# A change to a kernel

A Trainium2 kernel in Tile. Each change is traced through the code before it is run; then its result is given, and at the end why.

## The reference

~~~python
import numpy as np
def setup_inputs():
    return {
        "x": np.random.randn(8192, 8192).astype(np.float32),
    }
def reference(x: np.ndarray) -> np.ndarray:
    return np.std(x, axis=1)
import numpy as _np_drawn
_drawn = setup_inputs
def setup_inputs():
    _np_drawn.random.seed(6380020)
    return _drawn()
~~~

## The kernel

This version passes the check below.

~~~python
from contextlib import ExitStack
import concourse.bass as bass
import concourse.tile as tile
from concourse import bass_utils, mybir
from concourse._compat import with_exitstack
FP32 = mybir.dt.float32
ACTF = mybir.ActivationFunctionType
ALU = mybir.AluOpType
@with_exitstack
def kernel_body(
    ctx: ExitStack,
    tc: tile.TileContext,
    x: bass.AP,
    out: bass.AP,
):
    ctx.enter_context(tc.tile_critical())
    std_kernel(ctx, tc.nc, x, out)
def std_kernel(ctx, nc, x, out):
    P = nc.NUM_PARTITIONS
    R, C = x.shape
    N = float(C)
    F = nc.vector.BN_STATS_FMAX
    SD = nc.vector.BN_STATS_DIM
    AX = mybir.AxisListType.X
    TR = 4
    G = (R // P - TR) // 2
    B0 = 2 * (G - 1)
    T0 = 2 * G * P
    xg = x[0:T0, :].rearrange("(g p j) m -> g p (j m)", g=G, p=P, j=2)
    xt_rows = x[T0:R, :].rearrange("(t p) m -> t p m", p=P)
    out_g = out[0:T0].rearrange("(g q) -> g q", q=2 * P)
    out_t = out[T0:R].rearrange("(t p) -> t p", p=P)
    out_l = out[T0:T0 + P].rearrange("(b i) -> b i", b=4)
    ACT_ROW = 3072
    N_D = float(C - ACT_ROW)
    H = C // 2
    pieces = [(3072, 768), (1536, 1024), (1024, 0), (1024, 512), (512, 0), (512, 0), (512, 0)]
    def sb(name, shape, dt=FP32):
        return ctx.enter_context(nc.sbuf_tensor(name, shape, dt))[:]
    def sem(name):
        return ctx.enter_context(nc.semaphore(name))
    NBUF = 3
    buf = [sb(f"x{i}", [P, 2 * C]) for i in range(NBUF)]
    dump = sb("dump", [P, C], mybir.dt.uint8)
    s_all = sb("s_all", [P, 2 * G + TR])
    q_all = sb("q_all", [P, 2 * G + TR])
    half = sb("half", [P, 2])
    agg = sb("agg", [P, 2 * G + TR - 1 - B0, 2])
    ident = sb("ident", [P, P])
    cinv = sb("cinv", [P, 1])
    nd = sb("nd", [P, 1])
    vN = sb("vN", [P, 2 * G])
    m2 = sb("m2", [P, 2 * G])
    u = sb("u", [P, TR])
    w = sb("w", [P, TR])
    t3 = sb("t3", [P, TR - 1])
    warm = sb("warm", [P, 1])
    fin = sb("fin", [P, 33])
    tr = sb("tr", [P, 32])
    std_l = sb("std_l", [P, 32])
    std_t = sb("std_t", [TR - 1, P])
    std_g = sb("std_g", [G, P, 2])
    n_act = sum(1 for _, a in pieces if a)
    n_bn = sum(-(-(n - a) // F) for n, a in pieces)
    tri = sb("tri", [P, 3 * n_act + n_bn * SD])
    q_p = sb("q_p", [P, n_act])
    m_p = sb("m_p", [P, n_act])
    bns = [sb(f"bn{i}", [P, (C - ACT_ROW) // F * SD]) for i in range(2)]
    ps_t = ctx.enter_context(nc.psum_tensor("ps_t", [TR - 1, P], FP32))[:]
    ps_g = ctx.enter_context(nc.psum_tensor("ps_g", [G, 2, P], FP32))[:]
    class Line:
        def __init__(self, eng, name):
            self.eng, self.sem, self.n = eng, sem(name), 0
        def did(self, ins):
            ins.then_inc(self.sem, 1)
            self.n += 1
            return self.n
        def need(self, line, n):
            self.eng.wait_ge(line.sem, n)
    V = Line(nc.vector, "v")
    A = Line(nc.scalar, "a")
    Q = Line(nc.gpsimd, "q")
    T = Line(nc.tensor, "t")
    free, token, row_done, squared = sem("free"), sem("token"), sem("row_done"), sem("squared")
    lane = [sem(f"lane{i}") for i in range(NBUF)]
    NT = 4 + len(pieces)
    tail = [sem(f"tail{i}") for i in range(NT)]
    done_g, done_t, done_l = sem("done_g"), sem("done_t"), sem("done_l")
    def landed(g):
        return lane[g % NBUF], 16 * (g // NBUF + 1)
    xl, xa, xb = (buf[k % NBUF] for k in (G - 1, G, G + 1))
    for eng in (nc.vector, nc.scalar):
        eng.addr_align(128, offset=0, max_nops=0)
    for g in range(G):
        if g >= NBUF:
            nc.sync.wait_ge(free, g - NBUF + 1)
        nc.sync.dma_start(out=buf[g % NBUF], in_=xg[g]).then_inc(lane[g % NBUF], 16)
    nc.sync.wait_ge(free, G - NBUF + 1)
    for i, t in enumerate((1, 2)):
        nc.sync.dma_start(out=xa[:, i * C:(i + 1) * C], in_=xt_rows[t]).then_inc(tail[i], 16)
    nc.sync.wait_ge(free, G - NBUF + 2)
    for h in range(2):
        nc.sync.dma_start(out=xb[:, h * H:(h + 1) * H],
                          in_=xt_rows[3][:, h * H:(h + 1) * H]).then_inc(tail[2 + h], 16)
    c0 = 0
    for i, (n, _) in enumerate(pieces):
        nc.sync.dma_start(out=xb[:, C + c0:C + c0 + n],
                          in_=xt_rows[0][:, c0:c0 + n]).then_inc(tail[4 + i], 16)
        c0 += n
    def q_op(op, *args, **kw):
        Q.need(Q, Q.n)
        return Q.did(op(*args, **kw))
    q_warm = Q.did(nc.gpsimd.memset(warm, 1.0))
    Q.did(nc.gpsimd.memset(ident, 1.0))
    q_op(nc.gpsimd.affine_select, out=ident, in_=ident, compare_op=ALU.is_equal,
                   fill=0.0, base=0, pattern=[[-1, P]], channel_multiplier=1)
    Q.did(nc.gpsimd.memset(cinv, 1.0 / N))
    Q.did(nc.gpsimd.memset(nd, N_D))
    for j, a in enumerate(a for _, a in pieces if a):
        Q.did(nc.gpsimd.memset(tri[:, 3 * j:3 * j + 1], float(a)))
    Q.did(nc.gpsimd.memset(fin, 0.0))
    v_group = []
    for g in range(G - 1):
        nc.vector.wait_ge(*landed(g))
        v_group.append(V.did(nc.vector.reduce_sum(
            out=s_all[:, 2 * g:2 * g + 2],
            in_=buf[g % NBUF].rearrange("p (j m) -> p j m", j=2), axis=AX)))
    def squash(src, n, func, acc, scale=1.0):
        A.need(A, A.n)
        return nc.scalar.activation(out=dump[:, 0:n], in_=src, func=func, scale=scale, accum_out=acc)
    LOOPS = (G - 1) // NBUF
    A.need(Q, q_warm)
    A.did(nc.scalar.activation(out=warm, in_=warm, func=ACTF.Sqrt))
    with nc.scalar.Fori(0, LOOPS * 2 * NBUF, 2 * NBUF) as col:
        for b in range(NBUF):
            nc.scalar.wait_ge(token, 1)
            nc.scalar.nop().then_inc(token, -1)
            for j in range(2):
                squash(buf[b][:, j * C:(j + 1) * C], C, ACTF.Square,
                       q_all[:, bass.ds(col + (2 * b + j), 1)]).then_inc(row_done, 1)
                nc.scalar.wait_ge(row_done, 1)
                nc.scalar.nop().then_inc(row_done, -1)
            nc.scalar.nop().then_inc(squared, 1)
    a_group = {}
    for g in range(LOOPS * NBUF, G - 1):
        nc.scalar.wait_ge(*landed(g))
        for j in range(2):
            a_group[g] = A.did(squash(buf[g % NBUF][:, j * C:(j + 1) * C], C, ACTF.Square,
                                      q_all[:, 2 * g + j:2 * g + j + 1]))
    a_groups = A.n
    for g in range(G - 1):
        if g < LOOPS * NBUF:
            nc.tensor.wait_ge(*landed(g))
            nc.tensor.nop().then_inc(token, 1)
        T.need(V, v_group[g])
        if g in a_group:
            T.need(A, a_group[g])
        else:
            nc.tensor.wait_ge(squared, g + 1)
        nc.tensor.nop().then_inc(free, 1)
    def bn_cols(bn, k, src):
        n = src.shape[1]
        for d0 in range(0, n, F):
            V.did(nc.vector.bn_stats(out=bn[:, k * SD:(k + 1) * SD], in_=src[:, d0:min(n, d0 + F)]))
            k += 1
        return k
    def aggregated(out_ap, bn):
        V.need(V, V.n)
        return V.did(nc.vector.bn_aggr(out=out_ap, in_=bn))
    def shared(r, parts):
        bn = bns[r % 2]
        k = 0
        for i, (src, arrived) in enumerate(parts):
            a = ACT_ROW // len(parts)
            qa, sa = (q_all[:, r:r + 1], s_all[:, r:r + 1]) if i == 0 else (half[:, 1:2], half[:, 0:1])
            nc.scalar.wait_ge(*arrived)
            A.did(squash(src[:, 0:a], a, ACTF.Square, qa))
            A.did(squash(src[:, 0:a], a, ACTF.Copy, sa))
            nc.vector.wait_ge(*arrived)
            k = bn_cols(bn, k, src[:, a:src.shape[1]])
        aggregated(agg[:, r - B0, :], bn)
    def joined(out_ap, r0, r1):
        n = r1 - r0
        ndb = nd.to_broadcast((P, n))
        cb = cinv.to_broadcast((P, n))
        dm, dv = agg[:, r0 - B0:r1 - B0, 0], agg[:, r0 - B0:r1 - B0, 1]
        u_, w_ = u[:, 0:n], w[:, 0:n]
        q_op(nc.gpsimd.tensor_mul, u_, dm, dm)
        q_op(nc.gpsimd.tensor_add, u_, u_, dv)
        q_op(nc.gpsimd.tensor_mul, u_, u_, ndb)
        q_op(nc.gpsimd.tensor_add, u_, u_, q_all[:, r0:r1])
        q_op(nc.gpsimd.tensor_mul, w_, dm, ndb)
        q_op(nc.gpsimd.tensor_add, w_, w_, s_all[:, r0:r1])
        q_op(nc.gpsimd.tensor_mul, w_, w_, w_)
        q_op(nc.gpsimd.tensor_mul, w_, w_, cb)
        return q_op(nc.gpsimd.tensor_sub, out_ap, u_, w_)
    last = landed(G - 1)
    shared(B0, [(xl[:, 0:C], last)])
    shared(B0 + 1, [(xl[:, C:2 * C], last)])
    v_pair, a_pair = V.n, A.n
    shared(2 * G, [(xa[:, 0:C], (tail[0], 16))])
    Q.need(V, v_group[-1])
    Q.need(A, a_groups)
    q_op(nc.gpsimd.tensor_mul, m2[:, 0:B0], s_all[:, 0:B0], s_all[:, 0:B0])
    q_op(nc.gpsimd.tensor_mul, m2[:, 0:B0], m2[:, 0:B0], cinv.to_broadcast((P, B0)))
    q_op(nc.gpsimd.tensor_sub, vN[:, 0:B0], q_all[:, 0:B0], m2[:, 0:B0])
    Q.need(V, v_pair)
    Q.need(A, a_pair)
    q_groups = joined(vN[:, B0:2 * G], B0, 2 * G)
    vg = vN.rearrange("p (g j) -> p g j", j=2)
    T.need(Q, q_groups)
    for j in range(2):
        T.did(nc.tensor.transpose(ps_g[:, j, :], vg[:, :, j], ident))
    shared(2 * G + 1, [(xa[:, C:2 * C], (tail[1], 16))])
    A.need(T, T.n)
    for j in range(2):
        a_std = A.did(nc.scalar.activation(out=std_g[:, :, j], in_=ps_g[:, j, :], func=ACTF.Sqrt,
                                           scale=1.0 / N))
    nc.sync.wait_ge(A.sem, a_std)
    nc.sync.dma_start(out=out_g, in_=std_g.rearrange("g p j -> g (p j)")).then_inc(done_g, 16)
    r = 2 * G + 2
    shared(r, [(xb[:, 0:H], (tail[2], 16)), (xb[:, H:C], (tail[3], 16))])
    v_blocks, a_blocks = V.n, A.n
    c0, k, j = C, 0, 0
    for i, (n, a) in enumerate(pieces):
        src = xb[:, c0:c0 + n]
        if a:
            cnt, mean, m2v = (tri[:, 3 * j + e:3 * j + e + 1] for e in range(3))
            nc.scalar.wait_ge(tail[4 + i], 16)
            A.did(squash(src[:, 0:a], a, ACTF.Copy, mean, scale=1.0 / a))
            A.did(squash(src[:, 0:a], a, ACTF.Square, q_p[:, j:j + 1]))
            if j == 0:
                Q.need(V, v_blocks)
                Q.need(A, a_blocks)
                q_op(nc.gpsimd.tensor_add, s_all[:, r:r + 1], s_all[:, r:r + 1], half[:, 0:1])
                q_op(nc.gpsimd.tensor_add, q_all[:, r:r + 1], q_all[:, r:r + 1], half[:, 1:2])
                T.need(Q, joined(t3, 2 * G, r + 1))
                T.did(nc.tensor.transpose(ps_t, t3, ident))
            Q.need(A, A.n)
            q_op(nc.gpsimd.tensor_mul, m_p[:, j:j + 1], mean, mean)
            q_op(nc.gpsimd.tensor_mul, m_p[:, j:j + 1], m_p[:, j:j + 1], cnt)
            q_op(nc.gpsimd.tensor_sub, m2v, q_p[:, j:j + 1], m_p[:, j:j + 1])
            j += 1
        nc.vector.wait_ge(tail[4 + i], 16)
        k = bn_cols(tri[:, 3 * n_act:], k, src[:, a:n])
        c0 += n
    A.need(T, T.n)
    a_std = A.did(nc.scalar.activation(out=std_t, in_=ps_t, func=ACTF.Sqrt, scale=1.0 / N))
    nc.sync.wait_ge(A.sem, a_std)
    nc.sync.dma_start(out=out_t[1:TR], in_=std_t).then_inc(done_t, 16)
    V.need(Q, Q.n)
    aggregated(fin[:, 0:2], tri)
    V.need(V, V.n)
    v_fin = V.did(nc.vector.transpose(out=tr, in_=fin[:, 1:33]))
    A.need(V, v_fin)
    A.did(nc.scalar.activation(out=std_l, in_=tr, func=ACTF.Sqrt))
    A.need(A, A.n)
    nc.scalar.dma_start(out=out_l, in_=std_l[0:P:32, :]).then_inc(done_l, 16)
    nc.sync.wait_ge(done_g, 16)
    nc.sync.wait_ge(done_t, 16)
    nc.sync.wait_ge(done_l, 16)
_INS = ['x']
_OUTS = [((8192,), 'float32')]
def kernel(**inputs):
    import numpy as _np
    import concourse.bacc as _bacc
    import concourse.tile as _tile
    from concourse import mybir as _mybir
    from concourse.bass_utils import run_bass_kernel_spmd as _run
    nc = _bacc.Bacc("TRN2", target_bir_lowering=False, num_devices=1)
    arrays, args = {}, []
    for name in _INS:
        a = _np.ascontiguousarray(inputs[name])
        if a.dtype.kind in "iu":
            a = a.astype(_np.int64)
        arrays[f"in_{name}_dram"] = a
        args.append(nc.dram_tensor(f"in_{name}_dram", a.shape, _mybir.dt.from_np(a.dtype), kind="ExternalInput").ap())
    for i, (shape, dtype) in enumerate(_OUTS):
        dt = _mybir.dt.from_np(_np.dtype(dtype))
        args.append(nc.dram_tensor(f"out_{i}_dram", shape, dt, kind="ExternalOutput").ap())
    with _tile.TileContext(nc) as tc:
        kernel_body(tc, *args)
    r = _run(nc, [arrays], core_ids=[0])
    got = tuple(r.results[0][f"out_{i}_dram"] for i in range(len(_OUTS)))
    return got[0]
~~~

## The check

Each version is built for the chip and then run in the instruction-level simulator with its race detector on. The run must end, and the outputs must be finite and agree with the reference within bounds. A version can fail by a data race, a semaphore race, a deadlock, NaN or inf, wrong values, a read of memory that it has not written, or a refusal by the build. The simulator fills memory that was never written with NaN and refuses most reads of bytes that still belong to an earlier tile. Tile gives a tile its slot at its first write; tiles of one tag take their slots in the order in which the code first writes them, while other ready work may be reordered; a deadlock over slots is found when the kernel is built.

## Change 1, to the kernel above

~~~diff
--- before.py
+++ after.py
@@ -13,9 +13,8 @@
     x: bass.AP,
     out: bass.AP,
 ):
-    ctx.enter_context(tc.tile_critical())
-    std_kernel(ctx, tc.nc, x, out)
-def std_kernel(ctx, nc, x, out):
+    ctx.enter_context(tc.tile_critical(sync_engine=mybir.EngineType.Pool))
+    nc = tc.nc
     P = nc.NUM_PARTITIONS
     R, C = x.shape
     N = float(C)
@@ -34,7 +33,7 @@
     ACT_ROW = 3072
     N_D = float(C - ACT_ROW)
     H = C // 2
-    pieces = [(3072, 768), (1536, 1024), (1024, 0), (1024, 512), (512, 0), (512, 0), (512, 0)]
+    pieces = [(3072, 768), (1536, 1024), (1024, 0), (1024, 512), (512, 0), (512, 0), (256, 0), (256, 0)]
     def sb(name, shape, dt=FP32):
         return ctx.enter_context(nc.sbuf_tensor(name, shape, dt))[:]
     def sem(name):
@@ -51,8 +50,7 @@
     nd = sb("nd", [P, 1])
     vN = sb("vN", [P, 2 * G])
     m2 = sb("m2", [P, 2 * G])
-    u = sb("u", [P, TR])
-    w = sb("w", [P, TR])
+    u, w, uq, wq = (sb(n, [P, TR]) for n in ("u", "w", "uq", "wq"))
     t3 = sb("t3", [P, TR - 1])
     warm = sb("warm", [P, 1])
     fin = sb("fin", [P, 33])
@@ -87,32 +85,34 @@
     tail = [sem(f"tail{i}") for i in range(NT)]
     done_g, done_t, done_l = sem("done_g"), sem("done_t"), sem("done_l")
     def landed(g):
-        return lane[g % NBUF], 16 * (g // NBUF + 1)
+        return lane[g % NBUF], 16 * (g // NBUF + 1 + (g % NBUF == 0))
     xl, xa, xb = (buf[k % NBUF] for k in (G - 1, G, G + 1))
     for eng in (nc.vector, nc.scalar):
         eng.addr_align(128, offset=0, max_nops=0)
-    for g in range(G):
+    def load(dst, src, s):
+        nc.sync.dma_start(out=dst, in_=src).then_inc(s, 16)
+    load(buf[0][:16], xg[0][:16], lane[0])
+    load(buf[0][16:], xg[0][16:], lane[0])
+    for g in range(1, G):
         if g >= NBUF:
             nc.sync.wait_ge(free, g - NBUF + 1)
-        nc.sync.dma_start(out=buf[g % NBUF], in_=xg[g]).then_inc(lane[g % NBUF], 16)
+        load(buf[g % NBUF], xg[g], lane[g % NBUF])
     nc.sync.wait_ge(free, G - NBUF + 1)
     for i, t in enumerate((1, 2)):
-        nc.sync.dma_start(out=xa[:, i * C:(i + 1) * C], in_=xt_rows[t]).then_inc(tail[i], 16)
+        load(xa[:, i * C:(i + 1) * C], xt_rows[t], tail[i])
     nc.sync.wait_ge(free, G - NBUF + 2)
     for h in range(2):
-        nc.sync.dma_start(out=xb[:, h * H:(h + 1) * H],
-                          in_=xt_rows[3][:, h * H:(h + 1) * H]).then_inc(tail[2 + h], 16)
+        load(xb[:, h * H:(h + 1) * H], xt_rows[3][:, h * H:(h + 1) * H], tail[2 + h])
     c0 = 0
     for i, (n, _) in enumerate(pieces):
-        nc.sync.dma_start(out=xb[:, C + c0:C + c0 + n],
-                          in_=xt_rows[0][:, c0:c0 + n]).then_inc(tail[4 + i], 16)
+        load(xb[:, C + c0:C + c0 + n], xt_rows[0][:, c0:c0 + n], tail[4 + i])
         c0 += n
     def q_op(op, *args, **kw):
         Q.need(Q, Q.n)
         return Q.did(op(*args, **kw))
     q_warm = Q.did(nc.gpsimd.memset(warm, 1.0))
     Q.did(nc.gpsimd.memset(ident, 1.0))
-    q_op(nc.gpsimd.affine_select, out=ident, in_=ident, compare_op=ALU.is_equal,
+    q_ident = q_op(nc.gpsimd.affine_select, out=ident, in_=ident, compare_op=ALU.is_equal,
                    fill=0.0, base=0, pattern=[[-1, P]], channel_multiplier=1)
     Q.did(nc.gpsimd.memset(cinv, 1.0 / N))
     Q.did(nc.gpsimd.memset(nd, N_D))
@@ -184,7 +184,7 @@
         ndb = nd.to_broadcast((P, n))
         cb = cinv.to_broadcast((P, n))
         dm, dv = agg[:, r0 - B0:r1 - B0, 0], agg[:, r0 - B0:r1 - B0, 1]
-        u_, w_ = u[:, 0:n], w[:, 0:n]
+        u_, w_ = uq[:, 0:n], wq[:, 0:n]
         q_op(nc.gpsimd.tensor_mul, u_, dm, dm)
         q_op(nc.gpsimd.tensor_add, u_, u_, dv)
         q_op(nc.gpsimd.tensor_mul, u_, u_, ndb)
@@ -194,21 +194,33 @@
         q_op(nc.gpsimd.tensor_mul, w_, w_, w_)
         q_op(nc.gpsimd.tensor_mul, w_, w_, cb)
         return q_op(nc.gpsimd.tensor_sub, out_ap, u_, w_)
+    def v_op(op, *args, **kw):
+        V.need(V, V.n)
+        return V.did(op(*args, **kw))
     last = landed(G - 1)
+    V.need(A, a_groups)
+    v_op(nc.vector.scalar_tensor_tensor, out=m2[:, 0:B0], in0=s_all[:, 0:B0], scalar=1.0 / N,
+         in1=s_all[:, 0:B0], op0=ALU.mult, op1=ALU.mult)
+    v_op(nc.vector.tensor_sub, vN[:, 0:B0], q_all[:, 0:B0], m2[:, 0:B0])
     shared(B0, [(xl[:, 0:C], last)])
     shared(B0 + 1, [(xl[:, C:2 * C], last)])
-    v_pair, a_pair = V.n, A.n
+    a_pair = A.n
     shared(2 * G, [(xa[:, 0:C], (tail[0], 16))])
-    Q.need(V, v_group[-1])
-    Q.need(A, a_groups)
-    q_op(nc.gpsimd.tensor_mul, m2[:, 0:B0], s_all[:, 0:B0], s_all[:, 0:B0])
-    q_op(nc.gpsimd.tensor_mul, m2[:, 0:B0], m2[:, 0:B0], cinv.to_broadcast((P, B0)))
-    q_op(nc.gpsimd.tensor_sub, vN[:, 0:B0], q_all[:, 0:B0], m2[:, 0:B0])
-    Q.need(V, v_pair)
-    Q.need(A, a_pair)
-    q_groups = joined(vN[:, B0:2 * G], B0, 2 * G)
+    V.need(A, a_pair)
+    dm, dv = agg[:, 0:2, 0], agg[:, 0:2, 1]
+    u_, w_ = u[:, 0:2], w[:, 0:2]
+    v_op(nc.vector.tensor_mul, u_, dm, dm)
+    v_op(nc.vector.tensor_add, u_, u_, dv)
+    v_op(nc.vector.scalar_tensor_tensor, out=u_, in0=u_, scalar=N_D, in1=q_all[:, B0:2 * G],
+         op0=ALU.mult, op1=ALU.add)
+    V.did(nc.vector.scalar_tensor_tensor(out=w_, in0=dm, scalar=N_D, in1=s_all[:, B0:2 * G],
+                                         op0=ALU.mult, op1=ALU.add))
+    v_op(nc.vector.scalar_tensor_tensor, out=w_, in0=w_, scalar=1.0 / N, in1=w_,
+         op0=ALU.mult, op1=ALU.mult)
+    v_groups = v_op(nc.vector.tensor_sub, vN[:, B0:2 * G], u_, w_)
     vg = vN.rearrange("p (g j) -> p g j", j=2)
-    T.need(Q, q_groups)
+    T.need(V, v_groups)
+    T.need(Q, q_ident)
     for j in range(2):
         T.did(nc.tensor.transpose(ps_g[:, j, :], vg[:, :, j], ident))
     shared(2 * G + 1, [(xa[:, C:2 * C], (tail[1], 16))])
@@ -254,8 +266,8 @@
     v_fin = V.did(nc.vector.transpose(out=tr, in_=fin[:, 1:33]))
     A.need(V, v_fin)
     A.did(nc.scalar.activation(out=std_l, in_=tr, func=ACTF.Sqrt))
-    A.need(A, A.n)
-    nc.scalar.dma_start(out=out_l, in_=std_l[0:P:32, :]).then_inc(done_l, 16)
+    nc.sync.wait_ge(A.sem, A.n)
+    nc.sync.dma_start(out=out_l, in_=std_l[0:P:32, :]).then_inc(done_l, 16)
     nc.sync.wait_ge(done_g, 16)
     nc.sync.wait_ge(done_t, 16)
     nc.sync.wait_ge(done_l, 16)
~~~

### Trace

1. Hunks in order.
- a. `tile_critical(sync_engine=mybir.EngineType.Pool)`; the body is inlined.
- b. `pieces`: the last 512 becomes 256+256; touches `n_bn`, `tri`, `NT`, `tail`.
- c. New tiles `uq`, `wq`.
- d. `landed` adds 16 on lane 0; group 0 loads as two DMAs (partitions 0:16, 16:128) on `lane[0]`; `load` helper.
- e. `q_ident` names the `affine_select` count.
- f. `joined` uses `uq`, `wq`.
- g. The group variance moves from GpSimd to VectorE: `m2`, `vN`, `u`, `w`, `agg`, `s_all`, `q_all`; TensorE waits on `v_groups` and `q_ident`.
- h. The `out_l` store moves to the sync queue.

2. Constants. R//P = 64, G = 30, B0 = 58, T0 = 7680, LOOPS = 29//3 = 9, so groups 0..26 are squared in the `Fori` loop and 27, 28 are in `a_group`. `xl` = buf[2], `xa` = buf[0], `xb` = buf[1]. `agg` has 60+4-1-58 = 5 rows. N_D = 5120.

3. Hunk a. The code behind `sync_engine=` is not printed; nothing in the verdict rests on it.

4. Hunk b. The sum is 3072+1536+1024+1024+512+512+256+256 = 8192. `n_bn`, with F = 512: 2304→5, 512→1, 1024→2, 512→1, 512→1, 512→1, 256→1, 256→1 = 13, formerly 12. `bn_cols` writes exactly 13 chunks, so `tri[:, 9:]` is fully written before `bn_aggr`. Does `bn_aggr` cope with a count of 256? The triples carry their count (`tri[:, 3*j]` holds `float(a)`), so each chunk is weighted by its own size. `NT` = 12 and `tail[4+i]` reaches index 11. One more semaphore.

5. Space. buf is 3 × 64 KiB = 196608 bytes, `dump` 8192, total 204800. Small tiles: `ident` 512, `std_t` 512, `std_g` 1024, the rest about 2.2 KiB. That gives roughly 209000 against about 208 KiB = 212992, so under 5 KiB remain. The growth is `uq`, `wq` 16 bytes each and `tri` by SD×4 = 24 bytes; with padding to 32 bytes about 100 bytes. The sum in bytes: s_all 256, q_all 256, half 32, agg 64, cinv 32, nd 32, vN 256, m2 256, four of u 128, t3 32, warm 32, fin 160, tr 128, std_l 128, tri 352, q_p 32, m_p 32, bns 512 = 2720; plus 2048 and 204800 = 209568, below 212992.

6. Hunk d, counts. `landed(0)` = 16×(0+1+1) = 32; both halves increment 16 each, giving 32. `landed(3)` = 48, `landed(27)` = 16×11 = 176: 32 plus nine loads = 176. `landed(1)` = 16, `landed(29)` = lane[2], 160: ten loads. All thresholds are reachable.

7. Can a wait on `lane[0]` be met by mixed increments? The Trainium skill, DMA: Bandwidth & Descriptors, warns that two DMAs in flight on one semaphore can satisfy an intermediate threshold early. Here every waiter (vector, tensor, scalar) uses `landed`, and no wait at 16 exists on lane 0; 32 needs both DMAs whole. The next increment is g = 3, behind `wait_ge(free, 1)`, which TensorE raises after `landed(0)`, `v_group[0]` and `squared ≥ 1`. The vector and tensor waits at 32 are thus both ordered before the third increment. The halves write disjoint partitions; 16 and 112 are both multiples of 16, and an SBUF DMA operand starting at partition 16 takes it from dim 0.

8. Hunk g, first pair. `V.need(A, a_groups)` covers the squares of groups 27, 28 and, through ScalarE's in-loop `row_done` waits, the loop's writes to `q_all[:, 0:54]`; it is the same wait that GpSimd held. `v_op` waits on V.n, covering all 29 `reduce_sum` writes to `s_all[:, 0:58]`, replacing `Q.need(V, v_group[-1])`. The op gives (s/N)·s; `tensor_sub` waits on it and gives q − s²/N. Concurrent ScalarE writes to columns 58, 59 are disjoint. Deadlock? `a_groups` needs only `landed(27)`, `landed(28)`, which need `free` from groups up to 25, raised on earlier vector work. No cycle.

9. Hunk g, pair join. `agg[:, 0:2]` is written by `bn_aggr` in the first two `shared` calls; the first `v_op` waits on V.n, which includes them. `V.need(A, a_pair)` precedes reads of `q_all[:, 58:60]` and `s_all[:, 58:60]`. u = (dm²+dv)·N_D + q. The unguarded `V.did(...out=w_...)` reads `dm` and `s_all`, both ordered by earlier waits on the vector queue, and writes `w_` for the first time; its neighbour before writes `u_`, a different tile, and only reads `u_`, `q_all`. The next `v_op` waits on V.n, covering both. w = (w/N)·w, then vN = u − w, matching `joined`. `u`, `w` are written before their first read. All operands are fp32 SBUF starting at partition 0 with immediate scalars, which VectorE accepts; `dm` has stride 2.

10. `bns` reuse. `shared(60)` uses bns[0], last read by the `bn_aggr` of r = 58. Between them lies `aggregated` of r = 59 with `V.need(V, V.n)`, which covers that read. `shared(61)` writes bns[1], read at r = 59, and is preceded by the new `v_op` waits.

11. Removed GpSimd block. Its waits were `Q.need(V, v_group[-1])`, `Q.need(A, a_groups)`, `Q.need(V, v_pair)`, `Q.need(A, a_pair)` and the `q_op` self-waits. The remaining `joined(t3, 60, 63)` sits behind `Q.need(V, v_blocks)` and `Q.need(A, a_blocks)`, later counts than those. Its reads of `cinv`, `nd` follow `q_op` self-waits that cover the memsets. `uq`, `wq` with n = 3 are each written by a `tensor_mul` before any read, and no longer share bytes with VectorE's `u`, `w`.

12. Who orders `ident` for the `ps_g` transposes? Formerly `q_groups`; now `T.need(Q, q_ident)`, count 3. `vN` is ordered by `T.need(V, v_groups)`, a count later than the `vN[:, 0:58]` write. ScalarE's `mean` writes to `tri[:, 3j+1]` are disjoint from the memsets of `tri[:, 3j]`. The `fin` memset and the count memsets are covered by `V.need(Q, Q.n)` before `bn_aggr`. VectorE's `bn_stats` into `tri[:, 9:]` touch no GpSimd bytes.

13. Tail loads into `xa`, `xb` wait on `free ≥ 28` and `≥ 29`, unchanged: groups 27 and 28 released after their vector and scalar reads. The new vector ops read neither buffer.

14. Hunk h. `wait_ge(A.sem, A.n)` follows the Sqrt into `std_l` whose increment is attached to the activation. A.sem is incremented by one engine only. Sync reaches it after the `out_t` store, and the final waits on `done_*` follow. No engine waits on sync at that point, so no cycle forms.

15. Weighing. No fault follows from the printed lines. The riskiest new access is the read of buf[0] after the split load on one semaphore, closed by the `(g % NBUF == 0)` term in `landed` and `wait_ge(free, 1)` before group 3. Next is the unguarded write of `w_`, closed by the following `v_op` wait. The residual doubt is the unprinted `sync_engine` argument. The forecast is a pass.

Verdict before the run: it passes the check (chance of passing: 82 in 100).

### Result

The version passed the check. It also gave the right result on a Trainium2 chip.

## Why change 1 passed

A near version read memory that it had not written, or went out of bounds:

~~~text
RuntimeError: Attempt to read data for sbuf tensor x0 (id: 9) accessed memory that's potentially conflicting with
  - first0 (line 45, id: 6)
~~~

From that version to this one:

~~~diff
--- before.py
+++ after.py
@@ -14,4 +14,5 @@
     out: bass.AP,
 ):
+    ctx.enter_context(tc.tile_critical(sync_engine=mybir.EngineType.Pool))
     nc = tc.nc
     P = nc.NUM_PARTITIONS
@@ -37,15 +38,6 @@
         return ctx.enter_context(nc.sbuf_tensor(name, shape, dt))[:]
     def sem(name):
-        return tc.alloc_semaphore(name)
+        return ctx.enter_context(nc.semaphore(name))
     NBUF = 3
-    def load(dst, src, s):
-        return nc.sync.dma_start(out=dst, in_=src).then_inc(s, 16)
-    lane = [sem(f"lane{i}") for i in range(NBUF)]
-    with ExitStack() as early:
-        buf0 = [early.enter_context(nc.sbuf_tensor(f"first{i}", [P, 2 * C], FP32))[:] for i in range(NBUF)]
-        first = [load(buf0[0][:16], xg[0][:16], lane[0]), load(buf0[0][16:], xg[0][16:], lane[0])]
-        first += [load(buf0[g], xg[g], lane[g]) for g in range(1, NBUF)]
-        for ins in first:
-            tc.no_tile_sem_insts.add(ins.ins.name)
     buf = [sb(f"x{i}", [P, 2 * C]) for i in range(NBUF)]
     dump = sb("dump", [P, C], mybir.dt.uint8)
@@ -89,4 +81,5 @@
     T = Line(nc.tensor, "t")
     free, token, row_done, squared = sem("free"), sem("token"), sem("row_done"), sem("squared")
+    lane = [sem(f"lane{i}") for i in range(NBUF)]
     NT = 4 + len(pieces)
     tail = [sem(f"tail{i}") for i in range(NT)]
@@ -95,10 +88,13 @@
         return lane[g % NBUF], 16 * (g // NBUF + 1 + (g % NBUF == 0))
     xl, xa, xb = (buf[k % NBUF] for k in (G - 1, G, G + 1))
-    tc.no_sync_barrier()
-    ctx.enter_context(tc.tile_critical(sync_engine=mybir.EngineType.Pool))
     for eng in (nc.vector, nc.scalar):
         eng.addr_align(128, offset=0, max_nops=0)
-    for g in range(NBUF, G):
-        nc.sync.wait_ge(free, g - NBUF + 1)
+    def load(dst, src, s):
+        nc.sync.dma_start(out=dst, in_=src).then_inc(s, 16)
+    load(buf[0][:16], xg[0][:16], lane[0])
+    load(buf[0][16:], xg[0][16:], lane[0])
+    for g in range(1, G):
+        if g >= NBUF:
+            nc.sync.wait_ge(free, g - NBUF + 1)
         load(buf[g % NBUF], xg[g], lane[g % NBUF])
     nc.sync.wait_ge(free, G - NBUF + 1)
~~~

The exposed place is the first read of `buf[0]` (tensor `x0`) after the split load. Two things keep it right. `load(buf[0][:16], xg[0][:16], lane[0])` and `load(buf[0][16:], ...)` write all 128 partitions under the name that `reduce_sum` and `squash` read. `landed(0)` = 32 needs both DMAs whole, and `wait_ge(free, 1)` holds back the next load on `lane[0]`, group 3. The Trainium skill, DMA: Bandwidth & Descriptors, warns that an intermediate count on a shared semaphore can pass early; no wait at 16 exists on lane 0.

The near version shows what the first point prevents. It loaded groups 0 to 2 into `first0`..`first2`, released them on leaving `with ExitStack() as early`, allocated `x0`..`x2` afterwards and began its loop at `range(NBUF, G)`. Nothing wrote `x0` before group 0 was read. The message names the pair: a read of `x0` touched memory "potentially conflicting with" `first0`. The reader is likely the `reduce_sum` or the Square of group 0.

The deciding rule is the check's, seen in the message: most reads of bytes that still belong to an earlier tile are refused. Whether that aliasing would work on a chip is not run. The version that loads straight into `buf` also gave the right result on the chip.

The trace in hindsight. Steps 6, 7 and 15 decided it: `landed(0)` = 32, `landed(27)` = 176 and `landed(29)` = 160 recount correctly, as do `n_bn` = 13 and 209568 bytes.

Step 8's "needs only `landed(27)`, `landed(28)`" is false: ScalarE must first pass `q_warm` and 27 `token` waits. `q_warm` is GpSimd's first instruction and the tokens rest on earlier loads and earlier vector and ScalarE work, so no cycle forms.

No step stated that the first loads write `x0` under its own name, the point on which the near version failed.

Step 5's "about 2.2 KiB" for the rest is false by its own sum, 2720 bytes. Its growth of "about 100 bytes" is 64 with that padding, because `tri` goes from 324 to 348 bytes and both pad to 352.

Step 3 left `sync_engine=` unprinted, and its "nothing in the verdict rests on it" does not agree with step 15, which names that argument as the residual doubt. Steps 4 and 5 assumed F = 512, SD = 6, weighting by count in `bn_aggr` and 32-byte padding. The pass and the chip run settle `sync_engine=`, the 256-wide chunks and the space.

To carry over. When the first loads of a buffer ring are split or moved earlier, check that they write the very tensor that the first readers name, and that every wait on the shared semaphore counts all the DMAs in flight on it, save those issued behind a wait for the counted ones.
